# A change to a kernel

A Trainium2 kernel in Tile for eight cores. Each change is traced through the code before it is run; then its result is given, and at the end why.

## The inputs

From the reference program:

~~~python
D_MODEL = 1024
BATCH = 1
SEQ = 512
DEPTH = 1
DEC_BATCH = 1
DEC_SEQ = 256
PAST_LEN = 128
N_META = 16
HEAD_DIM = 64
N_HEADS = 8
N_KV = 2
GROUP = N_HEADS // N_KV
ATTN_WIDTH = N_HEADS * HEAD_DIM
KV_WIDTH = N_KV * HEAD_DIM
WINDOW = 128
BLOCK = 128
ROPE_THETA = 10000.0
HY_WIDTH = D_MODEL // 2
HY_ORDER = 2
HY_PROJ = (HY_ORDER + 1) * HY_WIDTH
SHORT_CONV = 3
FILT_EMB = 33
FILT_BANDS = (FILT_EMB - 1) // 2
FILT_HIDDEN = 64
FILT_OUT = 2 * HY_ORDER * HY_WIDTH
DECAY_TARGET = 1e-2
FAST_DECAY_PCT = 0.3
SLOW_DECAY_PCT = 1.5
N_EXPERTS = 16
CAPACITY_FACTOR = 2
D_EXPERT = 2048
EPS = 1e-6
IN_COLS = ATTN_WIDTH + 2 * KV_WIDTH + HY_PROJ + 2 * D_MODEL
SPLITS = [ATTN_WIDTH, ATTN_WIDTH + KV_WIDTH, ATTN_WIDTH + 2 * KV_WIDTH,
          ATTN_WIDTH + 2 * KV_WIDTH + HY_PROJ, ATTN_WIDTH + 2 * KV_WIDTH + HY_PROJ + D_MODEL]
kernel_name = 'hybrid_swa_hyena_ec_moe_encoder'
F32 = jnp.float32
~~~

The reference program's inputs, by name, type and shape, before any split over the cores:

~~~text
x_prompt: bfloat16 [1, 512, 1024]
x_sample: bfloat16 [1, 256, 1024]
meta_tokens: bfloat16 [16, 1024]
norm_mix_g: bfloat16 [1, 1024]
w_in: bfloat16 [1, 1024, 4352]
attn_sink: bfloat16 [1, 8]
hy_conv_w: bfloat16 [1, 3, 1536]
hy_conv_b: bfloat16 [1, 1536]
hy_filt_w1: bfloat16 [1, 33, 64]
hy_filt_b1: bfloat16 [1, 64]
hy_filt_w2: bfloat16 [1, 64, 64]
hy_filt_b2: bfloat16 [1, 64]
hy_filt_w3: bfloat16 [1, 64, 64]
hy_filt_b3: bfloat16 [1, 64]
hy_filt_freq: bfloat16 [1, 64]
hy_filt_wout: bfloat16 [1, 64, 2048]
hy_skip: bfloat16 [1, 2, 512]
w_attn_up: bfloat16 [1, 512, 1024]
w_hyena_up: bfloat16 [1, 512, 1024]
w_out: bfloat16 [1, 1024, 1024]
norm_ffn_g: bfloat16 [1, 1024]
w_router: bfloat16 [1, 1024, 16]
w_exp_gate: bfloat16 [1, 16, 1024, 2048]
w_exp_up: bfloat16 [1, 16, 1024, 2048]
w_exp_down: bfloat16 [1, 16, 2048, 1024]
norm_final_g: bfloat16 [1024]
~~~

## The kernel

This version passes the check below. Parts that the changes do not touch are left out, as marked.

~~~python
import math
import numpy as np
import ml_dtypes
from concourse import mybir
import concourse.bass as bass
A8 = ("core_a", "core_b", "hbm")
GROUPS = [list(range(8))]
BF = mybir.dt.bfloat16
FH = mybir.dt.float16
F32 = mybir.dt.float32
ALU = mybir.AluOpType
ACT = mybir.ActivationFunctionType
AX = mybir.AxisListType
LP, LS, L = 528, 272, 800
EPS = 1e-6
FSC = 16.0
WR = 18
WR2 = 10
def input_shard_spec():
    return {
        "w_exp_gate": (None, A8, None, None),
        "w_exp_up": (None, A8, None, None),
        "w_exp_down": (None, A8, None, None),
    }
def _tables():
    f16 = np.float16
    tb = {}
    def dft(n):
        om = 2.0 * np.pi * (np.arange(n) + 0.5) / (2 * n)
        ph = np.arange(n)[:, None] * om[None, :]
        fwd = np.stack([np.cos(ph), -np.sin(ph)], 1) / FSC
        inv = np.stack([np.cos(ph).T, -np.sin(ph).T], 1) * (FSC / n)
        return fwd, inv
# ... lines 34 to 45 left out
    def zfeat(n):
        t = (np.arange(n, dtype=np.float32) / np.float32(n - 1)).astype(np.float64)
        f = np.linspace(1e-4, 15, 16, dtype=np.float32).astype(np.float64)
        ang = (2.0 * math.pi / n) * np.arange(n)[:, None] * f[None]
        return t, np.concatenate([t[:, None], np.cos(ang), -np.sin(ang)], -1).T
# ... lines 51 to 67 left out
    c4 = np.tile(np.cos(ang), (4, 1)); s4 = np.tile(np.sin(ang), (4, 1))
# ... lines 69 to 71 left out
    for b in (0, 64):
        for m in range(32):
            rt[b + m + 32, b + m] = -1.0
            rt[b + m, b + m + 32] = 1.0
    qq = np.arange(128)[:, None]; kk = np.arange(128)[None, :]
    ml = np.where(kk >= qq, 0.0, -1e30); mr = np.where(kk <= qq, 0.0, -1e30)
    eye = np.eye(128)
    tb["c16"] = np.concatenate([eye, rt], 1).astype(f16)
    tb["cbf"] = np.concatenate([eye, ml, mr], 1).astype(ml_dtypes.bfloat16)
    r = np.arange(8)[None, :]; i = np.arange(100)[:, None]
    kt = np.where(i < 66, 1023 - (66 * r + i), 1023 - (34 * r + i - 66))
    tb["kt"] = kt.astype(np.int32).T.copy()
    sel = np.zeros((8, 96, 2, 100), ml_dtypes.bfloat16)
    for c in range(8):
# ... lines 86 to 95 left out
TILES = [(0, 0, 128), (0, 128, 128), (0, 256, 128), (1, 0, 128), (1, 144, 128), (1, 272, 128)]
def kernel(tc, ins, outs):
    with tc.nc.allow_non_contiguous_dma(reason="column and table loads"):
        _kernel(tc, ins, outs)
def _kernel(tc, ins, outs):
    nc = tc.nc
    V, S, G, T, SP = nc.vector, nc.scalar, nc.gpsimd, nc.tensor, nc.sync
    mm = T.matmul
# ... lines 104 to 106 left out
    W = {k: v for k, v in ins.items()}
# ... lines 108 to 110 left out
    with est:
        wring = est.enter_context(tc.sbuf_pool(name="wring", bufs=WR))
        keep = est.enter_context(tc.sbuf_pool(name="keep", bufs=1))
        dram = est.enter_context(tc.tile_pool(name="dram", bufs=1, space=bass.MemoryType.DRAM))
        psx = [None]
        cnt = [0]
        def ps(shape, dt=F32):
            cnt[0] += 1
            return psx[0].tile(shape, dt, name="ps%d" % cnt[0], tag="ps")
        def kt(shape, dt, name):
            return keep.tile(shape, dt, name=name)
        def xchg(out, in_, pat, kind, stream):
            with tc.collective(replica_groups=GROUPS, shared_outs=[out], sems=1, stream=stream) as cc:
                (recv,) = cc.sems
                inc = cc.remote_dma_broadcast_einops(out, in_, remote_sem=recv, **{kind: pat})
                cc.wait_inc(recv, inc, acquire=[out])
# ... lines 127 to 135 left out
        gffn = kt([100, 1024], BF, "gffn")
        gfin = kt([100, 1024], BF, "gfin")
        hown = kt([100, 1024], F32, "hown")
        aoa = kt([64, 8, 100], FH, "aoa")
        aoh = kt([128, 8, 100], FH, "aoh")
        gr = kt([128, 8, 200], FH, "gr")
        negh = kt([128, 8], F32, "negh")
        id16 = c16[:, 0:128]
        rot = c16[:, 128:256]
        idbf = cbf[:, 0:128]
        mskl = cbf[:, 128:256]
        mskr = cbf[:, 256:384]
        id32 = c32[:, 0:128]
        V.memset(negh[:], -0.5)
        early = contextlib.ExitStack()
        ep = early.enter_context(tc.sbuf_pool(name="early", bufs=1))
# ... lines 152 to 155 left out
        def pst(shape, dt=F32):
            cnt[0] += 1
            return psa.tile(shape, dt, name="pa%d" % cnt[0], tag="pa")
        def et(shape, dt, name):
            return ep.tile(shape, dt, name=name)
# ... lines 161 to 165 left out
        xt = fpool.tile([128, 7, 1024], BF, name="xt")
        xp, xs, meta = W["x_prompt"][0], W["x_sample"][0], W["meta_tokens"]
        R = et([16, 192], BF, "R")
        G.dma_start(out=R[0:3, :].rearrange("t (s c) -> t s c", s=3), in_=W["hy_conv_w"][0].rearrange("t (s c) -> t s c", s=3)[:, :, bass.ds(pid * 64, 64)])
        G.dma_start(out=R[3:4, :].rearrange("t (s c) -> t s c", s=3), in_=W["hy_conv_b"][0:1, :].rearrange("t (s c) -> t s c", s=3)[:, :, bass.ds(pid * 64, 64)])
        S.dma_start(out=R[8:16, 0:128], in_=W["norm_mix_g"][0].rearrange("(k p) -> k p", p=128))
        SP.dma_start(out=xt[0:16, 0, :], in_=meta[:, :])
# ... lines 173 to 175 left out
        S.dma_start(out=cbf[:], in_=tabs["cbf"][:, :])
        S.dma_start(out=c16[:], in_=tabs["c16"][:, :])
        SP.dma_start(out=xt[:, 1:3, :], in_=xp[0:256, :].rearrange("(i p) d -> p i d", p=128))
        was = wa[:].bitcast(BF)
        def ldw(c0, n, off):
            SP.dma_start(out=was[:, :, c0:c0 + n], in_=win[:, bass.ds(off, n)].rearrange("(k p) c -> p k c", p=128))
        ldw(128, 64, pid * 64)
        ldw(192, 64, grp * 64 + 512)
        ldw(256, 64, grp * 64 + 640)
        ldw(320, 64, pid * 64 + 1792)
        SP.dma_start(out=xt[:, 3:5, :], in_=xp[256:512, :].rearrange("(i p) d -> p i d", p=128))
        SP.dma_start(out=xt[:, 5:7, :], in_=xs[:, :].rearrange("(i p) d -> p i d", p=128))
# ... lines 188 to 192 left out
        SP.dma_start(out=fw1[:], in_=W["hy_filt_w1"][0])
        SP.dma_start(out=zc[:], in_=tabs["zc"][:, :])
# ... lines 195 to 210 left out
        SP.dma_start(out=cs[:], in_=tabs["cs"][:, :])
        for b in range(2):
            SP.dma_start(out=wo4[64 * b:64 * b + 64], in_=W["hy_filt_wout"][0].rearrange("h (q c) -> h q c", q=4)[:, :, bass.ds(pid * 64, 64)])
        SP.dma_start(out=dec[:], in_=tabs["dec"][bass.ds(pid, 1), :, :].rearrange("o p (i c) -> (o p) i c", i=7))
        SP.dma_start(out=snk[:], in_=W["attn_sink"][0:1, bass.ds(pid, 1)].to_broadcast([128, 1]))
        SP.dma_start(out=bsk[:, 0:3, :], in_=W["hy_conv_b"][0:1, :].rearrange("t (s c) -> t s c", s=3)[:, :, bass.ds(pid * 64, 64)].to_broadcast([128, 3, 64]))
        SP.dma_start(out=bsk[:, 3:5, :], in_=W["hy_skip"][0:1, :, bass.ds(pid * 64, 64)].to_broadcast([128, 2, 64]))
        ldw(0, 64, pid * 64 + 768)
        ldw(64, 64, pid * 64 + 1280)
        SP.dma_start(out=fp4[:], in_=tabs["fp4"][:, :, :])
        SP.dma_start(out=fs2[:], in_=tabs["fs2"][:, :, :])
        SP.dma_start(out=flp[0:16, :], in_=tabs["flp"][:, :])
        SP.dma_start(out=fls[64:80, :], in_=tabs["fls"][:, :])
        ldw(384, 128, pid * 128 + 2304)
        ldw(512, 128, pid * 128 + 3328)
        SP.dma_start(out=ip4[:], in_=tabs["ip4"][:, :, :])
        SP.dma_start(out=is2[:], in_=tabs["is2"][:, :, :])
        SP.dma_start(out=ilp[0:16, :], in_=tabs["ilp"][:, :])
        SP.dma_start(out=ils[64:80, :], in_=tabs["ils"][:, :])
        wup, wout = [], []
        for j in range(4):
            w = wring.tile([128, 2, 1024], BF, name="w", tag="w")
# ... lines 233 to 236 left out
        bm = dram.tile([2, 16, 1024], BF, name="bm")
        bs = dram.tile([2, 16, 1024], BF, name="bs")
        SP.dma_start(out=bm[0], in_=meta[:, :])
        SP.dma_start(out=bm[1], in_=xp[bass.ds(prev * 66 + later * 50, 16), :])
        SP.dma_start(out=bs[0], in_=meta[:, :])
        SP.dma_start(out=bs[1], in_=xs[bass.ds(prev * 34 + later * 18, 16), :])
        for j in range(4):
            w = wring.tile([128, 2, 1024], BF, name="w", tag="w")
            SP.dma_start(out=w[:], in_=W["w_out"][0, 256 * j:256 * j + 256, :].rearrange("(r p) d -> p r d", p=128))
            wout.append(w)
        SP.dma_start(out=c32[:], in_=tabs["c32"][:, :])
        SP.dma_start(out=io[:], in_=tabs["io"][:, :])
        SP.dma_start(out=ktab[:], in_=tabs["kt"][bass.ds(pid, 1), :].rearrange("o p -> p o"))
        SP.dma_start(out=sel[:], in_=tabs["sel"][bass.ds(pid, 1), :, :].rearrange("o p f -> (o p) f"))
        SP.dma_start(out=wr[:], in_=W["w_router"][0].rearrange("(k p) e -> p k e", p=128))
        SP.dma_start(out=res[0:16, :], in_=bm[bass.ds(later, 1)].rearrange("o r d -> (o r) d"))
        SP.dma_start(out=res[16:66, :], in_=xp[bass.ds(pid * 66, 50), :])
        SP.dma_start(out=res[66:82, :], in_=bs[bass.ds(later, 1)].rearrange("o r d -> (o r) d"))
        SP.dma_start(out=res[82:100, :], in_=xs[bass.ds(pid * 34, 18), :])
        SP.dma_start(out=gffn[:], in_=W["norm_ffn_g"][0:1, :].to_broadcast([100, 1024]))
        SP.dma_start(out=gfin[:], in_=W["norm_final_g"].rearrange("(o d) -> o d", o=1).to_broadcast([100, 1024]))
        wg, wu, wd = W["w_exp_gate"][0], W["w_exp_up"][0], W["w_exp_down"][0]
        NA0 = WR - 8
# ... lines 260 to 262 left out
        def wtile(shape):
            p = order[nload[0]] or ring2[0]
            nload[0] += 1
            return p.tile(shape, BF, name="w", tag="w")
        chain, hook = [], [None]
        DEPTH = 4
        def wload(out, in_):
            for h in range(2):
                wload1(out[:, 2 * h:2 * h + 2] if out.shape[1] == 4 else out[:, h:h + 1], in_[:, 2 * h:2 * h + 2] if out.shape[1] == 4 else in_[:, h:h + 1])
        def wload1(out, in_):
            d = SP.dma_start(out=out, in_=in_)
            if len(chain) >= DEPTH:
                tc.add_manual_dep(d.ins, chain[-DEPTH], mybir.DependencyInfo(mybir.DependencyClass.Sync, mybir.DependencyReason.DATA), reason="bounded weight queue")
            chain.append(d.ins.name)
        def load_gu(e, f, i):
            src, hh = (wg, wu)[i // 2], i % 2
            w = wtile([128, 4, 512])
            if hook[0] is not None:
                G.tensor_copy(out=w[0:1, 0, 0:1], in_=hook[0])
                G.tensor_copy(out=w[0:1, 2, 0:1], in_=hook[0])
            wload(w[:], src[e, 512 * hh:512 * hh + 512, 512 * f:512 * f + 512].rearrange("(k p) c -> p k c", p=128))
            return w
        def load_d(e, q):
            w = wtile([128, 2, 1024])
            if hook[0] is not None:
                G.tensor_copy(out=w[0:1, 0, 0:1], in_=hook[0])
                G.tensor_copy(out=w[0:1, 1, 0:1], in_=hook[0])
            wload(w[:], wd[e, 256 * q:256 * q + 256, :].rearrange("(k p) c -> p k c", p=128))
            return w
        plan = [x for e in range(2) for x in ([("g", e, f, i) for f in range(4) for i in range(4)] + [("d", e, q) for q in range(8)])]
        gu_tiles, d_tiles = {}, {}
        def load_next(n):
            for x in plan[:n]:
                if x[0] == "g":
                    gu_tiles.setdefault(x[1:3], []).append(load_gu(*x[1:]))
                else:
                    d_tiles[x[1:]] = load_d(*x[1:])
            del plan[:n]
        load_next(NA0)
        ssq = et([128, 7], F32, "ssq")
        rs = et([128, 7], F32, "rs")
        V.memset(ssq[:], 1.0)
        S.activation(out=rs[:, 6:7], in_=negh[:, 0:1], func=ACT.Sin)
        msq = et([128, 7], F32, "msq")
        colt = et([128, 20], F32, "colt")
        w1f = et([33, 64], F32, "w1f"); w2f = et([128, 2, 128], F32, "w2f")
        fc = et([128, 4], F32, "fc"); bbi = et([128, 3], F32, "bbi")
        XT = [(0, 16, 0), (1, 128, 16), (2, 128, 144), (3, 128, 272), (4, 128, 400), (5, 128, 544), (6, 128, 672)]
        def x_sq(i, n):
            junk = xnp.tile([128, 1024], BF, name="junk")
            if i % 2 == 0:
                S.activation(out=junk[:n], in_=xt[:n, i, :], func=ACT.Square, accum_out=ssq[:n, i:i + 1])
            else:
                V.scalar_tensor_tensor(out=junk[:n], in0=xt[:n, i, :], scalar=1.0, in1=xt[:n, i, :], op0=ALU.mult, op1=ALU.mult, accum_out=ssq[:n, i:i + 1])
        def x_rs(a, b):
            V.tensor_scalar(out=msq[:, a:b], in0=ssq[:, a:b], scalar1=1.0 / 1024, scalar2=EPS, op0=ALU.mult, op1=ALU.add)
            G.tensor_tensor(out=rs[:, a:b], in0=msq[:, a:b], in1=negh[:, a:b], op=ALU.pow)
        def x_t(i, n, c0):
            xn = xnp.tile([128, 1024], FH, name="xn")
            if i % 3 == 1:
                S.activation(out=xn[:n], in_=xt[:n, i, :], func=ACT.Copy, scale=rs[:n, i:i + 1])
            else:
                V.tensor_scalar(out=xn[:n], in0=xt[:n, i, :], scalar1=rs[:n, i:i + 1], scalar2=None, op0=ALU.mult)
            p = ps([128, 8, 128], FH)
            for k in range(8):
                T.transpose(p[:, k, :n], xn[:n, 128 * k:128 * k + 128], id16[:n, :n])
            ev = (S.copy, V.tensor_copy)[i % 2]
            ev(out=nT[:, :, c0:c0 + n], in_=p[:, :, :n])
            if i == 0:
                V.tensor_copy(out=nT[:, :, 528:544], in_=p[:, :, :16])
        def cols():
            pr = ps([128, 20], BF)
            T.transpose(pr[:, 0:16], R[0:16, 0:128], idbf[0:16, 0:16])
            T.transpose(pr[:, 16:20], R[0:4, 64:192], idbf[0:4, 0:4])
            V.tensor_copy(out=colt[:], in_=pr[:])
            V.tensor_copy(out=w1f[:], in_=fw1[:])
            V.tensor_copy(out=w2f[:], in_=fw2[:])
            V.tensor_scalar(out=fc[:, 0:1], in0=colt[:, 4:5], scalar1=1.0 / (2 * math.pi), scalar2=None, op0=ALU.mult)
            V.tensor_scalar(out=bbi[:], in0=colt[:, 5:8], scalar1=fc[:, 0:1], scalar2=None, op0=ALU.mult)
        MG = 12582912.0
        cur = None
        def layer(ly, cur):
            p = ps([128, 400])
            if ly == 0:
                mm(p[0:64], w1f[:], zc[:, 0:400], start=True, stop=True)
                mm(p[64:128], w1f[:], zc[:, 400:800], start=True, stop=True)
            else:
                mm(p[:], w2f[:, ly - 1, :], cur[:], start=True, stop=True)
            u = rp.tile([128, 400], F32, name="fu", tag="t1")
            kk = rp.tile([128, 400], F32, name="fk", tag="t2")
            V.tensor_scalar(out=u[:], in0=p[:], scalar1=fc[:, 0:1], scalar2=bbi[:, ly:ly + 1], op0=ALU.mult, op1=ALU.add)
            V.tensor_scalar(out=kk[:], in0=u[:], scalar1=MG, scalar2=MG, op0=ALU.add, op1=ALU.subtract)
            V.tensor_tensor(out=u[:], in0=u[:], in1=kk[:], op=ALU.subtract)
            cur = et([128, 400], FH if ly == 2 else F32, "fa%d" % ly)
            S.activation(out=cur[:], in_=u[:], func=ACT.Sin, scale=6.283185)
            return cur
        for a, b in ((0, 3), (3, 5), (5, 7)):
            for i, n, c0 in XT[a:b]:
                x_sq(i, n)
            x_rs(a, b)
        def wscale(c0, c1):
            for k in range(8):
                V.tensor_scalar(out=wa[:, k, c0:c1], in0=was[:, k, c0:c1], scalar1=colt[:, 8 + k:9 + k], scalar2=None, op0=ALU.mult)
        CH = ((0, 264), (264, 264), (528, 272))
        def proj1(c0, ci, evac):
            t0, tn = CH[ci]
            p = ps([128, 272])
            for k in range(8):
                mm(p[:, :tn], wa[:, k, c0:c0 + 128], nT[:, k, t0:t0 + tn], start=(k == 0), stop=(k == 7))
            evac(ci, t0, tn, p)
        def proj(c0, n, evac, st=False):
            for ci in range(3):
                proj1(c0, ci, evac)
                if st:
                    step()
# ... lines 378 to 381 left out
        def ev_qk(ci, t0, tn, p):
            (V.tensor_copy if ci % 2 else S.copy)(out=qk[:, t0:t0 + tn], in_=p[:, :tn])
        def ev_pad(u):
            def f(ci, t0, tn, p):
                d = 1 + t0 if ci < 2 else 531
                (S.copy if ci % 2 else V.tensor_copy)(out=u[:, d:d + tn], in_=p[:, :tn])
            return f
        cols()
# ... lines 390 to 408 left out
        def mt_(shape, dt, name):
            return mid.tile(shape, dt, name=name)
# ... lines 411 to 419 left out
        for ci, (t0, tn) in enumerate(CH):
            p = ps([128, 272])
            mm(p[:, :tn], rot, qk[:, t0:t0 + tn], start=True, stop=True)
            c0 = t0 if ci < 2 else 0
            a = rp.tile([128, 272], F32, name="ra", tag="t1"); b = rp.tile([128, 272], F32, name="rb", tag="t2")
            G.tensor_tensor(out=a[:, :tn], in0=qk[:, t0:t0 + tn], in1=cs[:, c0:c0 + tn], op=ALU.mult)
            V.tensor_tensor(out=b[:, :tn], in0=p[:, :tn], in1=cs[:, 528 + c0:528 + c0 + tn], op=ALU.mult)
            V.tensor_tensor(out=qr[:, t0:t0 + tn], in0=a[0:64, :tn], in1=b[0:64, :tn], op=ALU.add)
            V.tensor_tensor(out=kro[:, t0:t0 + tn], in0=a[64:128, :tn], in1=b[64:128, :tn], op=ALU.add)
        vt = mt_([128, 8, 64], FH, "vt")
        pv = ps([128, 8, 64], FH)
        VT = [(1 + 128 * i, 128) for i in range(4)] + [(513, 16), (531, 128), (659, 128), (787, 16)]
        for i, (u0, n) in enumerate(VT):
            T.transpose(pv[0:n, i, :], ud[0:64, u0:u0 + n], id16[0:64, 0:64])
        for (a, b, n) in ((0, 4, 128), (4, 5, 16), (5, 7, 128), (7, 8, 16)):
            S.copy(out=vt[0:n, a:b, :], in_=pv[0:n, a:b, :])
        snk32 = mt_([128, 1], F32, "snk32")
        V.tensor_copy(out=snk32[:], in_=snk[:])
        wsd = mt_([128, 2, 2, 128], FH, "wsd")
        G.memset(wsd[:], 0.0)
        for b in range(2):
            hb_ = slice(64 * b, 64 * b + 64)
            for q, op in ((0, ALU.add), (1, ALU.subtract)):
                V.tensor_tensor(out=wsd[hb_, b, q, :].rearrange("p (a c) -> p a c", a=2), in0=wo4[hb_, 0:2, :], in1=wo4[hb_, 2:4, :], op=op)
        hsd = mt_([128, 7, 256], FH, "hsd")
        G.memset(hsd[:, 6, :], 0.0)
        for i, (hb, c0, n) in enumerate(TILES + [(1, 128, 16), (0, 384, 16)]):
            idx, ob = (i, 0) if i < 6 else (6, 0 if i == 6 else 64)
            p = ps([128, 256])
            mm(p[ob:ob + n, :], cur[:, c0:c0 + n], wsd[:, hb].rearrange("p a b -> p (a b)"), start=True, stop=True)
            V.tensor_tensor(out=hsd[ob:ob + n, idx, :].rearrange("p (q c) -> p q c", q=4), in0=p[ob:ob + n, :].rearrange("p (q c) -> p q c", q=4),
                            in1=dec[ob:ob + n, idx, :].unsqueeze(1).to_broadcast([n, 4, 64]), op=ALU.mult)
        alin = mt_([64, 800], FH, "alin")
        asend = mt_([64, 8, 100], FH, "asend")
        def attention():
# ... lines 455 to 460 left out
            def scores(B):
# ... lines 462 to 464 left out
                if j > 0:
                    mm(p[:nq, 0:128], idbf[:, :nq], mskl, start=False, stop=True, skip_group_check=True)
                if khi > q0 + 128:
                    rr = khi - q0 - 128
                    o0 = q0 + 128 - klo
                    mm(p[:nq, o0:o0 + rr], idbf[:, :nq], mskr[:, :rr], start=False, stop=True, skip_group_check=True)
                st = ap_.tile([128, 8], F32, name="st")
                pe = B["pe"] = ap_.tile([128, 384], FH, name="pe")
                V.reduce_max(out=st[:nq, 0:1], in_=p[:nq, :nk], axis=AX.X)
                V.tensor_scalar(out=st[:nq, 1:2], in0=st[:nq, 0:1], scalar1=snk32[:nq, 0:1], scalar2=-1.0, op0=ALU.max, op1=ALU.mult)
                S.activation(out=pe[:nq, :nk], in_=p[:nq, :nk], func=ACT.Exp, bias=st[:nq, 1:2], accum_out=st[:nq, 2:3])
                S.activation(out=st[:nq, 3:4], in_=snk32[:nq, :], func=ACT.Exp, bias=st[:nq, 1:2])
                B["st"] = st
            def probs(B):
                nq, nk, j, st, pe = (B[x] for x in ("nq", "nk", "j", "st", "pe"))
                V.tensor_tensor(out=st[:nq, 4:5], in0=st[:nq, 2:3], in1=st[:nq, 3:4], op=ALU.add)
                V.reciprocal(out=st[:nq, 5:6], in_=st[:nq, 4:5])
                V.tensor_scalar(out=pe[:nq, :nk], in0=pe[:nq, :nk], scalar1=st[:nq, 5:6], scalar2=None, op0=ALU.mult)
                nkt, full = -(-nk // 128), nk // 128
                pt = pst([128, 3, 128], FH)
                ptb = B["ptb"] = ap_.tile([128, 3, 128], FH, name="ptb")
                for b in range(nkt):
                    kn = min(128, nk - 128 * b)
                    T.transpose(pt[:kn, b, :nq], pe[:nq, 128 * b:128 * b + kn], id16[:nq, :nq])
                if full:
                    (S.copy if j % 2 else V.tensor_copy)(out=ptb[:, 0:full, :nq], in_=pt[:, 0:full, :nq])
                if nkt > full:
                    kn = nk - 128 * full
                    V.tensor_copy(out=ptb[:kn, full:nkt, :nq], in_=pt[:kn, full:nkt, :nq])
            def values(B):
                nq, nk, ptb = B["nq"], B["nk"], B["ptb"]
                nkt = -(-nk // 128)
                po = pst([64, 128])
                for b in range(nkt):
                    kn = min(128, nk - 128 * b)
                    mm(po[:, :nq], vt[:kn, B["vb"] + b, :], ptb[:kn, b, :nq], start=(b == 0), stop=(b == nkt - 1))
                t0 = B["base"] + B["q0"]
                S.copy(out=alin[:, t0:t0 + nq], in_=po[:, :nq])
            nb = len(blocks)
            for i in range(nb + 3):
# ... lines 505 to 514 left out
            V.tensor_copy(out=asend[:, :, 66:100], in_=alin[:, 528:800].rearrange("p (s a) -> p s a", a=34))
            xchg(aoa[:], asend[:], A2A, "rearrange", "p")
            yield
        att = attention()
        def step(n=1):
            for _ in range(n):
                next(att, None)
# ... lines 522 to 528 left out
        ST = [(1 + 128 * i, 128, i, 0) for i in range(4)] + [(531, 128, 4, 0), (659, 128, 5, 0), (513, 16, 6, 0), (787, 16, 6, 64)]
        pz = [ps([128, 4, 128]), ps([128, 3, 128])]
        for (u0, n, idx, ob) in ST:
            o = pz[0][ob:ob + n, idx, :] if idx < 4 else pz[1][ob:ob + n, idx - 4, :]
            for t in range(3):
                mm(o, ua[:, u0 + t - 1:u0 + t - 1 + n], diag[:, t, :], start=(t == 0), stop=(t == 2))
        for (p0, n, z_, i0, i1) in ((0, 128, 0, 0, 4), (0, 128, 1, 4, 6), (0, 16, 1, 6, 7), (64, 16, 1, 6, 7)):
            V.tensor_tensor(out=zx[p0:p0 + n, i0:i1, :], in0=pz[z_][p0:p0 + n, i0 - 4 * z_:i1 - 4 * z_, :],
                            in1=bsk[p0:p0 + n, 0:2, :].rearrange("p a c -> p (a c)").unsqueeze(1).to_broadcast([n, i1 - i0, 128]), op=ALU.add)
        def fwd(out_sl, rhs_p, part):
            for ft in range(4):
# ... lines 540 to 558 left out
        for part in range(2):
            pa, pb = ps([128, 4, 128]), ps([128, 3, 128])
            fwd(lambda idx, p0, n: (pa[p0:p0 + n, idx, :] if idx < 4 else pb[p0:p0 + n, idx - 4, :]),
                lambda i, p0, n: hsd[p0:p0 + n, i, 128 * part:128 * part + 128], part)
            for o in range(2):
                sa, sb = pa[:, :, 64 * o:64 * o + 64], pb[:, :, 64 * o:64 * o + 64]
                if part == 0:
                    sk = bsk[:, 3 + o, :].unsqueeze(1)
                    V.tensor_tensor(out=kr[:, part, o, 0:4, :], in0=sa, in1=sk.to_broadcast([128, 4, 64]), op=ALU.add)
                    V.tensor_tensor(out=kr[:, part, o, 4:7, :], in0=sb, in1=sk.to_broadcast([128, 3, 64]), op=ALU.add)
                else:
                    S.copy(out=kr[:, part, o, 0:4, :], in_=sa)
                    S.copy(out=kr[:, part, o, 4:7, :], in_=sb)
        yt = [mt_([128, 2, 7, 64], FH, "yt%d" % o) for o in range(2)]
        def spectral(rhs_p, o):
            zr, zi = ps([128, 7, 64]), ps([128, 7, 64])
            fwd(lambda idx, p0, n: zr[p0:p0 + n, idx, :], rhs_p, 0)
            fwd(lambda idx, p0, n: zi[p0:p0 + n, idx, :], rhs_p, 1)
            a = rp.tile([128, 7, 64], F32, name="ca", tag="t1"); b = rp.tile([128, 7, 64], F32, name="cb", tag="t2")
            V.tensor_tensor(out=a[:], in0=zr[:], in1=kr[:, 0, o], op=ALU.mult)
            V.tensor_tensor(out=b[:], in0=zi[:], in1=kr[:, 1, o], op=ALU.mult)
            G.tensor_tensor(out=yt[o][:, 0], in0=a[:], in1=b[:], op=ALU.subtract)
            a = rp.tile([128, 7, 64], F32, name="ca", tag="t1"); b = rp.tile([128, 7, 64], F32, name="cb", tag="t2")
            V.tensor_tensor(out=a[:], in0=zr[:], in1=kr[:, 1, o], op=ALU.mult)
            V.tensor_tensor(out=b[:], in0=zi[:], in1=kr[:, 0, o], op=ALU.mult)
            G.tensor_tensor(out=yt[o][:, 1], in0=a[:], in1=b[:], op=ALU.add)
        spectral(lambda i, p0, n: zx[p0:p0 + n, i, 0:64], 0)
        wscale(384, 640)
        gsend = mt_([128, 8, 200], FH, "gsend")
        def ev_gate(g):
            def f(ci, t0, tn, p):
                if ci < 2:
                    o = gsend[:, 4 * ci:4 * ci + 4, 100 * g:100 * g + 66]
                    i_ = p[:, :264].rearrange("p (s a) -> p s a", a=66)
                else:
                    o = gsend[:, :, 100 * g + 66:100 * g + 100]
                    i_ = p[:, :272].rearrange("p (s a) -> p s a", a=34)
                S.activation(out=o, in_=i_, func=ACT.Tanh, scale=0.5)
            return f
        proj(384, 128, ev_gate(0), True)
        proj(512, 128, ev_gate(1), True)
        V.tensor_scalar(out=gsend[:], in0=gsend[:], scalar1=0.5, scalar2=0.5, op0=ALU.mult, op1=ALU.add)
        xchg(gr[:], gsend[:], A2A, "rearrange", "g")
        pc = ps([128, 7, 64])
        for (u0, n, idx, ob) in ST:
            o = pc[ob:ob + n, idx, :]
            first = True
            if idx < 4 or (idx == 6 and ob == 0):
                t0 = 128 * idx if idx < 4 else 512
                for ft in range(4):
                    for part in range(2):
                        mm(o, ip4[:, ft, 528 * part + t0:528 * part + t0 + n], yt[0][:, part, ft, :], start=first, stop=False); first = False
                for part in range(2):
                    mm(o, ilp[:, 528 * part + t0:528 * part + t0 + n], yt[0][:, part, 6, :], start=False, stop=(part == 1))
            else:
                t0 = 128 * (idx - 4) if idx < 6 else 256
                for ft in range(2):
                    for part in range(2):
# ... lines 617 to 624 left out
        for ci, (t0, tn) in enumerate(CH):
            p = ps([128, 272])
            u0 = 1 + t0 if ci < 2 else 531
            for t in range(3):
                mm(p[64:128, :tn], diag2[:, t, :], ud[:, u0 + t - 1:u0 + t - 1 + tn], start=(t == 0), stop=(t == 2))
            S.activation(out=x2[64:128, t0:t0 + tn], in_=p[64:128, :tn], func=ACT.Identity, bias=colt[64:128, 19:20])
        for ci, (t0, tn) in enumerate(CH):
            p = ps([128, 272])
            o = p[64:128, :tn]
            first = True
            if ci < 2:
# ... lines 636 to 640 left out
                V.tensor_tensor(out=hsend[64:128, 4 * ci:4 * ci + 4, 0:66], in0=o.rearrange("p (s a) -> p s a", a=66), in1=x2[64:128, t0:t0 + tn].rearrange("p (s a) -> p s a", a=66), op=ALU.mult)
            else:
                for ft in range(2):
                    for part in range(2):
# ... lines 645 to 648 left out
        step(99)
        xchg(aoh[64:128], hsend[64:128], A2A, "rearrange", "s")
        early.close()
        psx[0] = est.enter_context(tc.psum_pool(name="psq", bufs=8, reuse_waits="tile"))
        ring2[0] = est.enter_context(tc.sbuf_pool(name="wring2", bufs=WR2, reuse_waits="tile"))
        late = est.enter_context(tc.sbuf_pool(name="late", bufs=1, reuse_waits="tile"))
        lr = est.enter_context(tc.sbuf_pool(name="lrot", bufs=2, reuse_waits="tile"))
        load_next(24 - NA0)
        def warm(n):
            p = ps([128, 384])
            for _ in range(n):
                tc.keep_in_program_order(mm(p[:], idbf, cbf[:], start=True, stop=True))
        def lt(shape, dt, name):
            return late.tile(shape, dt, name=name)
        mt = lt([128, 8, 100], FH, "mt")
        st2 = lt([100, 24], F32, "st2")
        junk2 = lt([100, 1024], BF, "junk2")
        S.activation(out=junk2[:], in_=res[:], func=ACT.Square, accum_out=st2[:, 16:17])
        V.tensor_scalar(out=st2[:, 17:18], in0=st2[:, 16:17], scalar1=1.0 / 1024, scalar2=EPS, op0=ALU.mult, op1=ALU.add)
        G.tensor_tensor(out=st2[:, 18:19], in0=st2[:, 17:18], in1=negh[0:100, 0:1], op=ALU.pow)
        V.tensor_tensor(out=st2[:, 19:20], in0=st2[:, 17:18], in1=st2[:, 18:19], op=ALU.mult)
        tas = []
        for hf in range(2):
            pa = ps([128, 4, 100])
            for m in range(4):
                d0 = 128 * (4 * hf + m)
                for r in range(8):
                    mm(pa[:, m, :], wup[r // 2][0:64, r % 2, d0:d0 + 128], aoa[:, r, :], start=(r == 0), stop=(r == 7))
            ta = lr.tile([128, 4, 100], F32, name="ta", tag="t1")
            V.tensor_tensor(out=ta[:], in0=pa[:], in1=gr[:, 4 * hf:4 * hf + 4, 0:100], op=ALU.mult)
            tas.append(ta)
        for hf in range(2):
            ph = ps([128, 4, 100])
            for m in range(4):
                d0 = 128 * (4 * hf + m)
                for r in range(8):
                    mm(ph[:, m, :], wup[r // 2][64:128, r % 2, d0:d0 + 128], aoh[64:128, r, :], start=(r == 0), stop=(r == 7))
            th = late.tile([128, 4, 100], F32, name="th")
            V.scalar_tensor_tensor(out=th[:], in0=ph[:], scalar=FSC, in1=gr[:, 4 * hf:4 * hf + 4, 100:200], op0=ALU.mult, op1=ALU.mult)
            V.tensor_tensor(out=mt[:, 4 * hf:4 * hf + 4, :], in0=tas[hf][:], in1=th[:], op=ALU.add)
        hq = lt([100, 1024], FH, "hq")
        hnT = lt([128, 8, 100], FH, "hnT")
        po2 = [ps([100, 512]), ps([100, 512])]
        for d in range(2):
            sl = slice(512 * d, 512 * d + 512)
            for m in range(8):
                mm(po2[d][:], mt[:, m, :], wout[m // 2][:, m % 2, sl], start=(m == 0), stop=(m == 7))
        phn = [ps([128, 4, 100], FH), ps([128, 4, 100], FH)]
        for d in range(2):
            sl = slice(512 * d, 512 * d + 512)
            V.tensor_tensor(out=hown[:, sl], in0=po2[d][:], in1=res[:, sl], op=ALU.add)
            V.scalar_tensor_tensor(out=hq[:, sl], in0=hown[:, sl], scalar=st2[:, 18:19], in1=gffn[:, sl], op0=ALU.mult, op1=ALU.mult)
            for k in range(4):
                T.transpose(phn[d][:, k, :], hq[:, 512 * d + 128 * k:512 * d + 128 * k + 128], id16[:100, :100])
            S.activation(out=junk2[:, sl], in_=hown[:, sl], func=ACT.Square, accum_out=st2[:, d:d + 1])
            (S.copy if d == 0 else V.tensor_copy)(out=hnT[:, 4 * d:4 * d + 4], in_=phn[d][:])
        hn = late.tile([100, 1024], FH, name="hn", tag="hn")
        pl = ps([100, 16])
        for k in range(8):
            mm(pl[:], hnT[:, k, :], wr[:, k, :], start=(k == 0), stop=(k == 7))
        V.tensor_tensor(out=st2[:, 2:3], in0=st2[:, 0:1], in1=st2[:, 1:2], op=ALU.add)
        V.tensor_scalar(out=st2[:, 2:3], in0=st2[:, 2:3], scalar1=1.0 / 1024, scalar2=EPS, op0=ALU.mult, op1=ALU.add)
        G.tensor_tensor(out=st2[:, 3:4], in0=st2[:, 2:3], in1=negh[0:100, 0:1], op=ALU.pow)
        V.tensor_tensor(out=st2[:, 3:4], in0=st2[:, 3:4], in1=st2[:, 19:20], op=ALU.mult)
        aff = lt([100, 16], F32, "aff")
        V.reduce_max(out=st2[:, 8:9], in_=pl[:], axis=AX.X, negate=True)
        V.tensor_tensor(out=st2[:, 8:9], in0=st2[:, 8:9], in1=st2[:, 3:4], op=ALU.mult)
        S.activation(out=aff[:], in_=pl[:], func=ACT.Exp, scale=st2[:, 3:4], bias=st2[:, 8:9], accum_out=st2[:, 9:10])
        V.reciprocal(out=st2[:, 10:11], in_=st2[:, 9:10])
        V.tensor_scalar(out=hn[:, 0:512], in0=hq[:, 0:512], scalar1=st2[:, 3:4], scalar2=None, op0=ALU.mult)
        S.activation(out=hn[:, 512:1024], in_=hq[:, 512:1024], func=ACT.Copy, scale=st2[:, 3:4])
        I32 = mybir.dt.int32
        afk = lt([100, 8, 4], F32, "afk")
        aff3 = aff[:].rearrange("p (s e) -> p s e", e=2)
        V.tensor_scalar(out=afk[:, :, 0:2], in0=aff3, scalar1=st2[:, 10:11], scalar2=1e-30, op0=ALU.mult, op1=ALU.max)
        V.tensor_scalar(out=afk[:, :, 2:4].bitcast(I32), in0=afk[:, :, 0:2].bitcast(I32), scalar1=-1024, scalar2=None, op0=ALU.bitwise_and)
        keyo = lt([100, 8, 2], F32, "keyo")
        V.tensor_tensor(out=keyo[:].bitcast(I32), in0=afk[:, :, 2:4].bitcast(I32), in1=ktab[:].unsqueeze(2).to_broadcast([100, 8, 2]), op=ALU.bitwise_or)
        kp = lt([100, 96], BF, "kp")
        V.memset(kp[:], 0.0)
        kr1 = lt([100, 16], F32, "kr1")
        kv = keyo[:].rearrange("p s e -> p (s e)")
        V.tensor_copy(out=kp[:, 0:16], in_=kv)
        V.tensor_tensor(out=kr1[:], in0=kv, in1=kp[:, 0:16], op=ALU.subtract)
        V.tensor_copy(out=kp[:, 32:48], in_=kr1[:])
        V.tensor_tensor(out=kp[:, 64:80], in0=kr1[:], in1=kp[:, 32:48], op=ALU.subtract)
        pkt = ps([96, 100], BF)
        T.transpose(pkt[:], kp[:], idbf[:100, :100])
        kts = lt([96, 100], BF, "kts")
        V.tensor_copy(out=kts[:], in_=pkt[:])
        V.tensor_copy(out=afk[:, :, 2:4], in_=keyo[:])
        warm(5)
        ka = lt([96, 8, 100], BF, "ka")
        xchg(ka[:], kts[:], "R p f -> S p R f", "repeat", "k")
        af4 = lt([100, 8, 4], F32, "af4")
        xchg(af4[:], afk[:], A2A, "rearrange", "a")
        V.scalar_tensor_tensor(out=hn[0:1, 0:1], in0=kts[0:1, 0:1], scalar=0.0, in1=hn[0:1, 0:1], op0=ALU.mult, op1=ALU.add)
        hall = late.tile([100, 8, 1024], FH, name="hall", tag="big")
        xchg(hall[:], hn[:], "R p f -> S p R f", "repeat", "h")
        hook[0] = ka[0:1, 0, 0:1]
        load_next(4)
        hook[0] = None
        load_next(len(plan))
        af, key = af4[:, :, 0:2], af4[:, :, 2:4]
        ahl = lt([100, 8, 2, 2], BF, "ahl")
        V.tensor_copy(out=ahl[:, :, :, 0], in_=af)
        V.tensor_tensor(out=ahl[:, :, :, 1], in0=af, in1=ahl[:, :, :, 0], op=ALU.subtract)
        nkey = lt([100, 8, 2], F32, "nkey")
        V.tensor_scalar(out=nkey[:], in0=key, scalar1=-1.0, scalar2=None, op0=ALU.mult)
        PT = lt([100, 8, 2, 100], FH, "PT")
        PP = lt([100, 8, 2, 100], FH, "PP")
        PO = lt([100, 8, 200], FH, "PO")
        row = lt([100, 2, 528], F32, "row")
        V.memset(row[:], 0.0)
        rk = lt([100, 2, 8], F32, "rk")
        gs = lt([100, 2], F32, "gs")
        xe = [lt([128, 8, 100], FH, "xe%d" % e) for e in range(2)]
        def rows(e, pin):
            s_ = sel[:, 100 * e:100 * e + 100]
            pk = [ps([100, 264]), ps([100, 264]), ps([100, 272])]
            keep_ = tc.keep_in_program_order if pin else (lambda x: x)
            keep_(mm(pk[2][:].rearrange("p (r i) -> p r i", i=34), s_, ka[:, :, 66:100], start=True, stop=True))
            for h in range(2):
                keep_(mm(pk[h][:].rearrange("p (r i) -> p r i", i=66), s_, ka[:, 4 * h:4 * h + 4, 0:66], start=True, stop=True))
            S.copy(out=row[64:100, e, 0:272], in_=pk[2][64:100, :])
            V.tensor_copy(out=row[0:66, e, 0:264], in_=pk[0][0:66, :])
            S.copy(out=row[0:66, e, 264:528], in_=pk[1][0:66, :])
        def choose(e):
            for r in range(8):
                if r % 3 == 0:
                    cm = lr.tile([100, 528], BF, name="cm")
                    V.tensor_scalar(out=cm[:], in0=row[:, e, :], scalar1=key[:, r, e:e + 1], scalar2=None, op0=ALU.is_gt, op1=ALU.add, accum_out=rk[:, e, r:r + 1])
                else:
                    cm = lr.tile([100, 528], BF, name="cs_")
                    S.activation(out=cm[:], in_=row[:, e, :], func=ACT.Sign, bias=nkey[:, r, e:e + 1], accum_out=rk[:, e, r:r + 1])
            for r in range(8):
                V.tensor_scalar(out=PP[:, r, e, :], in0=io[:, 0:100] if r % 3 == 0 else io[:, 100:200], scalar1=rk[:, e, r:r + 1], scalar2=None, op0=ALU.is_equal)
        def gather(e):
            for h in range(2):
                p = ps([128, 4, 100])
                for kk in range(4):
                    k = 4 * h + kk
                    for r in range(8):
                        mm(p[:, kk, :], hall[:, r, 128 * k:128 * k + 128], PP[:, r, e, :], start=(r == 0), stop=(r == 7))
                (S.copy if h else V.tensor_copy)(out=xe[e][:, 4 * h:4 * h + 4, :], in_=p[:])
        def transposed(e):
            p = ps([100, 2])
            for r in range(8):
                mm(p[:], PP[:, r, e, :], ahl[:, r, e, :], start=(r == 0), stop=(r == 7))
            V.reduce_sum(out=gs[:, e:e + 1], in_=p[:], axis=AX.X)
            pp = ps([100, 8, 100], FH)
            for r in range(8):
                T.transpose(pp[:, r, :], PP[:, r, e, :], id16[:100, :100])
            (S.copy if e else V.tensor_copy)(out=PT[:, :, e, :], in_=pp[:])
        rows(0, False)
        choose(0)
        warm(7)
        gather(0)
        rows(1, True)
        choose(1)
        YE1 = [late.tile([100, 8, 512], BF, name="ye1%d" % d) for d in range(2)]
        for e in range(2):
            hid = late.tile([128, 16, 100], BF, name="hid")
            for f in range(4):
                tl = gu_tiles[e, f]
                pg, pu = ps([128, 4, 100]), ps([128, 4, 100])
                for pt_, base in ((pg, 0), (pu, 2)):
                    for c in range(4):
                        for k in range(8):
                            mm(pt_[:, c, :], tl[base + k // 4][:, k % 4, 128 * c:128 * c + 128], xe[e][:, k, :], start=(k == 0), stop=(k == 7))
                sg = lr.tile([128, 4, 100], F32, name="sg", tag="t1")
                S.activation(out=sg[:], in_=pg[:], func=ACT.Silu)
                V.tensor_tensor(out=hid[:, 4 * f:4 * f + 4, :], in0=pu[:], in1=sg[:], op=ALU.mult)
            if e == 0:
                gather(1)
                transposed(0)
                transposed(1)
                xchg(PO[:], PT[:].rearrange("p r e t -> p r (e t)"), A2A, "rearrange", "t")
            if e == 0:
                YE0 = late.tile([100, 8, 1024], BF, name="ye0", tag="big")
            pd = [ps([100, 512]), ps([100, 512])]
            ys = late.tile([100, 1024], BF, name="ys")
            for d in range(2):
                for q in range(8):
                    for kk in range(2):
                        mm(pd[d][:], hid[:, 2 * q + kk, :], d_tiles[e, q][:, kk, 512 * d:512 * d + 512], start=(q == 0 and kk == 0), stop=(q == 7 and kk == 1))
                o = ys[:, 512 * d:512 * d + 512]
                if d:
                    S.activation(out=o, in_=pd[d][:], func=ACT.Copy, scale=gs[:, e:e + 1])
                else:
                    V.tensor_scalar(out=o, in0=pd[d][:], scalar1=gs[:, e:e + 1], scalar2=None, op0=ALU.mult)
                if e:
                    xchg(YE1[d][:], o, "R p f -> S p R f", "repeat", "y1%d" % d)
            if e == 0:
                xchg(YE0[:], ys[:], "R p f -> S p R f", "repeat", "y0")
        pieces = ((0, 512), (512, 256), (768, 256))
        pf = [ps([100, n]) for _, n in pieces]
        for j, (c0, n) in enumerate(pieces):
            for r in range(8):
                mm(pf[j][:], PO[:, r, 0:100], YE0[:, r, c0:c0 + n], start=(r == 0), stop=False)
        fin = late.tile([100, 1024], BF, name="fin", tag="hn")
        hg = late.tile([100, 1024], F32, name="hg", tag="ys")
        for j, (c0, n) in enumerate(pieces):
            d, o = c0 // 512, c0 % 512
            sl = slice(c0, c0 + n)
            for r in range(8):
                mm(pf[j][:], PO[:, r, 100:200], YE1[d][:, r, o:o + n], start=False, stop=(r == 7))
            V.tensor_tensor(out=hown[:, sl], in0=pf[j][:], in1=hown[:, sl], op=ALU.add)
            S.activation(out=junk2[:, sl], in_=hown[:, sl], func=ACT.Square, accum_out=st2[:, 4 + j:5 + j])
            V.scalar_tensor_tensor(out=hg[:, sl], in0=hown[:, sl], scalar=32.0, in1=gfin[:, sl], op0=ALU.mult, op1=ALU.mult)
        V.scalar_tensor_tensor(out=st2[:, 7:8], in0=st2[:, 4:5], scalar=1024.0 * EPS, in1=st2[:, 5:6], op0=ALU.add, op1=ALU.add)
        V.tensor_tensor(out=st2[:, 7:8], in0=st2[:, 7:8], in1=st2[:, 6:7], op=ALU.add)
        G.tensor_tensor(out=st2[:, 11:12], in0=st2[:, 7:8], in1=negh[0:100, 0:1], op=ALU.pow)
        V.tensor_scalar(out=fin[:, 0:576], in0=hg[:, 0:576], scalar1=st2[:, 11:12], scalar2=None, op0=ALU.mult)
        S.activation(out=fin[:, 576:1024], in_=hg[:, 576:1024], func=ACT.Copy, scale=st2[:, 11:12])
        fall = late.tile([100, 8, 1024], BF, name="fall", tag="big")
        xchg(fall[0:66], fin[0:66], "R p f -> S p R f", "repeat", "f")
        xchg(fall[66:100], fin[66:100], "R p f -> S p R f", "repeat", "f2")
        SP.dma_start(out=outs[0][0, 50:512, :].rearrange("(r i) d -> i r d", i=66), in_=fall[0:66, 1:8, :])
        S.dma_start(out=outs[0][0, 0:50, :], in_=fall[16:66, 0, :])
        SP.dma_start(out=outs[1][0, 18:256, :].rearrange("(r i) d -> i r d", i=34), in_=fall[66:100, 1:8, :])
        S.dma_start(out=outs[1][0, 0:18, :], in_=fall[82:100, 0, :])
~~~

## The check

Each version is built for the chip and then run in the instruction-level simulator with its race detector on. The run must end, and the outputs must be finite and agree with the reference within bounds. A version can fail by a data race, a semaphore race, a deadlock, NaN or inf, wrong values, a read of memory that it has not written, or a refusal by the build. The simulator fills memory that was never written with NaN and refuses most reads of bytes that still belong to an earlier tile. Tile gives a tile its slot at its first write; tiles of one tag take their slots in the order in which the code first writes them, while other ready work may be reordered; a deadlock over slots is found when the kernel is built. The race detector takes semaphore waits and drains, with what follows from them, as order. Queue order serves between TensorE's matmuls and transposes, except in the row-tile case below; on another engine it does not order a compute instruction's write after an earlier compute instruction's read, whatever the distance. It also counts as data races, when nothing orders them, two engines on one PSUM bank and 32-partition quadrant, reads included; two matmuls from different row tiles of one tiling mode into one bank and quadrant; and two Pool instructions in which different Q7 cores both read or both write the same 16 partitions, the cores being counted from each operand's start partition. A wait on an engine's compute instruction covers its earlier compute instructions. Most reads of SBUF or PSUM bytes last written under another tensor's name are refused, padding included.

## Change 1, to the kernel above

~~~diff
--- before.py
+++ after.py
@@ -806,7 +806,7 @@
         gather(0)
         rows(1, True)
         choose(1)
-        YE1 = [late.tile([100, 8, 512], BF, name="ye1%d" % d) for d in range(2)]
+        YE1 = [late.tile([100, 8, 512], BF, name="ye1%d" % d, tag="ye1%d" % d) for d in range(2)]
         for e in range(2):
             hid = late.tile([128, 16, 100], BF, name="hid")
             for f in range(4):
@@ -826,19 +826,33 @@
                 xchg(PO[:], PT[:].rearrange("p r e t -> p r (e t)"), A2A, "rearrange", "t")
             if e == 0:
                 YE0 = late.tile([100, 8, 1024], BF, name="ye0", tag="big")
-            pd = [ps([100, 512]), ps([100, 512])]
             ys = late.tile([100, 1024], BF, name="ys")
-            for d in range(2):
+            yT = late.tile([128, 8, 100], BF, name="yT")
+            py = [ps([128, 4, 100]), ps([128, 4, 100])]
+            def down(m):
                 for q in range(8):
                     for kk in range(2):
-                        mm(pd[d][:], hid[:, 2 * q + kk, :], d_tiles[e, q][:, kk, 512 * d:512 * d + 512], start=(q == 0 and kk == 0), stop=(q == 7 and kk == 1))
-                o = ys[:, 512 * d:512 * d + 512]
-                if d:
-                    S.activation(out=o, in_=pd[d][:], func=ACT.Copy, scale=gs[:, e:e + 1])
-                else:
-                    V.tensor_scalar(out=o, in0=pd[d][:], scalar1=gs[:, e:e + 1], scalar2=None, op0=ALU.mult)
+                        mm(py[m // 4][:, m % 4, :], d_tiles[e, q][:, kk, 128 * m:128 * m + 128], hid[:, 2 * q + kk, :], start=(q == 0 and kk == 0), stop=(q == 7 and kk == 1))
+            def back(d):
+                V.tensor_copy(out=yT[:, 4 * d:4 * d + 2], in_=py[d][:, 0:2])
+                S.copy(out=yT[:, 4 * d + 2:4 * d + 4], in_=py[d][:, 2:4])
+            def turn(d):
+                pt = ps([100, 512], BF)
+                for m in range(4):
+                    T.transpose(pt[:, 128 * m:128 * m + 128], yT[:, 4 * d + m, :], idbf)
+                V.tensor_scalar(out=ys[:, 512 * d:512 * d + 512], in0=pt[:], scalar1=gs[:, e:e + 1], scalar2=None, op0=ALU.mult)
                 if e:
-                    xchg(YE1[d][:], o, "R p f -> S p R f", "repeat", "y1%d" % d)
+                    xchg(YE1[d][:], ys[:, 512 * d:512 * d + 512], "R p f -> S p R f", "repeat", "y1%d" % d)
+            for m in range(4):
+                down(m)
+            back(0)
+            down(4)
+            down(5)
+            turn(0)
+            down(6)
+            down(7)
+            back(1)
+            turn(1)
             if e == 0:
                 xchg(YE0[:], ys[:], "R p f -> S p R f", "repeat", "y0")
         pieces = ((0, 512), (512, 256), (768, 256))
@@ -846,25 +860,33 @@
         for j, (c0, n) in enumerate(pieces):
             for r in range(8):
                 mm(pf[j][:], PO[:, r, 0:100], YE0[:, r, c0:c0 + n], start=(r == 0), stop=False)
-        fin = late.tile([100, 1024], BF, name="fin", tag="hn")
-        hg = late.tile([100, 1024], F32, name="hg", tag="ys")
+        hg = late.tile([100, 1032], BF, name="hg", tag="hn")
+        hg32 = hg[:].bitcast(F32)
+        SQ = (0, 513, 514)
+        fall = late.tile([100, 8, 1032], BF, name="fall", tag="big")
         for j, (c0, n) in enumerate(pieces):
             d, o = c0 // 512, c0 % 512
             sl = slice(c0, c0 + n)
             for r in range(8):
                 mm(pf[j][:], PO[:, r, 100:200], YE1[d][:, r, o:o + n], start=False, stop=(r == 7))
             V.tensor_tensor(out=hown[:, sl], in0=pf[j][:], in1=hown[:, sl], op=ALU.add)
-            S.activation(out=junk2[:, sl], in_=hown[:, sl], func=ACT.Square, accum_out=st2[:, 4 + j:5 + j])
-            V.scalar_tensor_tensor(out=hg[:, sl], in0=hown[:, sl], scalar=32.0, in1=gfin[:, sl], op0=ALU.mult, op1=ALU.mult)
-        V.scalar_tensor_tensor(out=st2[:, 7:8], in0=st2[:, 4:5], scalar=1024.0 * EPS, in1=st2[:, 5:6], op0=ALU.add, op1=ALU.add)
-        V.tensor_tensor(out=st2[:, 7:8], in0=st2[:, 7:8], in1=st2[:, 6:7], op=ALU.add)
-        G.tensor_tensor(out=st2[:, 11:12], in0=st2[:, 7:8], in1=negh[0:100, 0:1], op=ALU.pow)
-        V.tensor_scalar(out=fin[:, 0:576], in0=hg[:, 0:576], scalar1=st2[:, 11:12], scalar2=None, op0=ALU.mult)
-        S.activation(out=fin[:, 576:1024], in_=hg[:, 576:1024], func=ACT.Copy, scale=st2[:, 11:12])
-        fall = late.tile([100, 8, 1024], BF, name="fall", tag="big")
-        xchg(fall[0:66], fin[0:66], "R p f -> S p R f", "repeat", "f")
-        xchg(fall[66:100], fin[66:100], "R p f -> S p R f", "repeat", "f2")
-        SP.dma_start(out=outs[0][0, 50:512, :].rearrange("(r i) d -> i r d", i=66), in_=fall[0:66, 1:8, :])
-        S.dma_start(out=outs[0][0, 0:50, :], in_=fall[16:66, 0, :])
-        SP.dma_start(out=outs[1][0, 18:256, :].rearrange("(r i) d -> i r d", i=34), in_=fall[66:100, 1:8, :])
-        S.dma_start(out=outs[1][0, 0:18, :], in_=fall[82:100, 0, :])
+            S.activation(out=junk2[:, sl], in_=hown[:, sl], func=ACT.Square, accum_out=hg32[:, SQ[j]:SQ[j] + 1])
+            V.scalar_tensor_tensor(out=hg[:, 2 + c0:2 + c0 + n], in0=hown[:, sl], scalar=32.0, in1=gfin[:, sl], op0=ALU.mult, op1=ALU.mult)
+            a, b = ((0, 514), (514, 770), (770, 1030))[j]
+            xchg(fall[:, :, a:b], hg[:, a:b], "R p f -> S p R f", "repeat", "f%d" % j)
+        f32v = fall[:].rearrange("p r f -> p (r f)").bitcast(F32).rearrange("p (r f) -> p r f", r=8)
+        fr = late.tile([100, 3, 8], F32, name="fr")
+        V.scalar_tensor_tensor(out=fr[:, 0, :], in0=f32v[:, :, SQ[0]], scalar=1024.0 * EPS, in1=f32v[:, :, SQ[1]], op0=ALU.add, op1=ALU.add)
+        V.tensor_tensor(out=fr[:, 1, :], in0=fr[:, 0, :], in1=f32v[:, :, SQ[2]], op=ALU.add)
+        G.tensor_tensor(out=fr[:, 2, :], in0=fr[:, 1, :], in1=negh[0:100, :], op=ALU.pow)
+        foh = [late.tile([100, 4, 1024], BF, name="fo%d" % h, tag="ye1%d" % h) for h in range(2)]
+        for r in range(8):
+            (V.tensor_scalar(out=foh[r // 4][:, r % 4, :], in0=fall[:, r, 2:1026], scalar1=fr[:, 2, r:r + 1], scalar2=None, op0=ALU.mult) if r not in (2, 5)
+             else S.activation(out=foh[r // 4][:, r % 4, :], in_=fall[:, r, 2:1026], func=ACT.Copy, scale=fr[:, 2, r:r + 1]))
+            if r == 0:
+                SP.dma_start(out=outs[0][0, 0:50, :], in_=foh[0][16:66, 0, :])
+                SP.dma_start(out=outs[1][0, 0:18, :], in_=foh[0][82:100, 0, :])
+            if r in (3, 7):
+                a = r - 2 if r == 3 else 4
+                SP.dma_start(out=outs[0][0, 66 * a - 16:66 * r + 50, :].rearrange("(r i) d -> i r d", i=66), in_=foh[r // 4][0:66, a % 4:r % 4 + 1, :])
+                SP.dma_start(out=outs[1][0, 34 * a - 16:34 * r + 18, :].rearrange("(r i) d -> i r d", i=34), in_=foh[r // 4][66:100, a % 4:r % 4 + 1, :])
~~~

### Trace

1. The diff, in order:
 - `YE1` gains tags `ye10`, `ye11`.
 - `pd` gives way to `py` (two `[128, 4, 100]` PSUM tiles) plus `yT` `[128, 8, 100]` BF. `down` makes the weights stationary, `back` copies PSUM to `yT`, and `turn` transposes into `pt` `[100, 512]` BF and scales by `gs` into `ys`.
 - `fin` goes. `hg` becomes `[100, 1032]` BF under tag `hn`, with F32 view `hg32`. `fall` becomes `[100, 8, 1032]`, allocated earlier.
 - Each of three pieces is sent on its own stream `f0`..`f2`, the squares riding along. The norm is finished on the receiver in `fr`, and `foh` (tags `ye10`, `ye11`) feeds the output DMAs.

2. `down(m)`: out `py[m // 4][:, m % 4, :]` is `[128, 100]`, stationary `d_tiles[e, q][:, kk, 128*m:...]` is `[128, 128]`, moving `hid[:, 2*q+kk, :]` is `[128, 100]`, the last two BF.
 - Contraction runs over hidden row 256q + 128kk + p, as in the removed matmuls. m=0 covers columns 0..127, m=4 covers 512..639, m=7 covers 896..1023.
 - Each bank holds 4·100·4 = 1600 bytes, under 2048.
 - Could `start` of group m=1 spoil group m=0? The Trainium skill says a first matmul clears the bits over the bank, not the data; group 0 has had all sixteen matmuls by then. The order m=0..7 never holds two groups open in one bank, and the transposes between go to `pt`, another bank.

3. `back(d)`: `V.tensor_copy` reads `py[d][:, 0:2]` and `S.copy` reads `py[d][:, 2:4]`, one bank, all quadrants. Nothing in the data orders them, and the check counts reads. Are they concurrent? Both access one tile, and Tile serializes any same-bank pair from two engines within a tensor, so a wait is emitted between the two. `back(0)` beside `down(4)` touches `py[0]` and `py[1]`, different banks. `back(1)` comes after `down(7)`: its `S.copy` depends on it by data, and its `V.tensor_copy` by the same-bank serialization.

4. `turn(d)`: each transpose takes `yT[:, 4d+m, :]` `[128, 100]` with identity `idbf` `[128, 128]` into `pt[:, 128m:128m+128]` `[100, 128]`, BF to BF.
 - Every run is 128 two-byte elements starting at a multiple of 256 bytes, so the skill's pairwise-word rule for two-byte transposes puts each element at its own address.
 - `yT` is written in full for d: columns 4d, 4d+1 by V and 4d+2, 4d+3 by S.
 - `V.tensor_scalar` reads PSUM BF and writes SBUF, which is legal. `gs[:, e]` is per token, and tokens lie on the partitions of `pt`.
 - For e=1 the send takes `ys[:, 0:512]` after `turn(0)`; `turn(1)` writes the other half. In e=1 the first `ys` write waits for the release of the e=0 tile, whose last reader is the `y0` send.

5. PSUM slots, eight of tag `ps`. The order of first writes per expert tail is `py[0]`, `py[1]` (at `down(4)`), `pt` of d=0, `pt` of d=1, then after e=1 `pf[0..2]`: seven tiles. Each old tile has a reader issued earlier than the new writer. `pf` remains open as before, with no later allocation. No cycle. Weight slots: each `d_tiles` entry was held until the second d pass and is now held until `down(7)`, so its release depends on nothing later.

6. Tag slots and space. `ys` shrinks from 4096 (old `hg`) to 2048; `yT` adds 1600, `fr` 96, `big` 128, `hn` about 32: net about −192 bytes per partition. `foh[h]` is 4·1024·2 = 8192, equal to `YE1[d]`.
 - `foh[0]` is first written at r=0, `foh[1]` at r=4. Both are after the `pf` matmuls that read `YE1`, and data passes through `fall` from those matmuls.
 - `fall` reuses the `big` slot after `YE0`, whose readers are the first `pf` loop, in code before the send. Peers' writes are gated by the collective on `shared_outs`, the same construct already used on this slot.

7. Columns of `hg`. `hg32` index 0 is BF columns 0,1; 513 is 1026,1027; 514 is 1028,1029. Payload lies at 2+c0.
 - j=0 sends 0:514: its squares and 512 values.
 - j=1 sends 514:770: 256 values; its squares are at 1026, outside this piece.
 - j=2 sends 770:1030: 256 values (to 1026), then squares of j=1 and j=2.
 - Columns 1030 and 1031 are never written; does anything read them? `f32v` takes indices 0, 513, 514 only, and payload reads stop at 1026. No unwritten byte is read.
 - Writes for j=1 start at 514 and do not touch bytes the first send reads.

8. The F32 view: 8·1032 BF becomes 4128 F32, split by r=8 into 516 per row, so `f32v[:, r, 513]` is BF column 1026 of row r. The element address 2064·r + 2052 is a multiple of 4. `accum_out` lands in an F32 view, so no low-precision accumulation arises there.

9. Could the low half of an F32 square, carried by a BF transfer, look like NaN? Its 16 bits can have an all-ones exponent. The send is BF to BF with no cast, so it moves bytes; compute instructions read those bytes only as F32. Whether a finiteness test inspects a DMA's payload is not shown. This is a residual risk, not a found fault.

10. Arithmetic: `fr[:, 0]` = (s0 + 1024·EPS) + s1, `fr[:, 1]` adds s2, and `pow` with `negh[0:100, :]` `[100, 8]` = −0.5. Times 32 this is (mean+EPS)^−0.5. Row r of `fall` holds core r's rows and sums, so `fr[:, 2, r]` matches. `hg` and `yT` add BF roundings, about 2^-9 relative each, the same size as the existing BF steps.

11. Outputs. r=0: rows 0:50 from partitions 16:66, and 0:18 from 82:100. r=3: a=1, rows 50:248 = 3·66 from slots 1:4, and 18:120 = 3·34. r=7: a=4, rows 248:512 = 4·66 from slots 0:4, and 120:256 = 4·34. All rows are covered once. V and S (r=2, 5) write separate rows of `foh`, and the DMAs depend on them through Tile.

12. The three sends write strided slices `fall[:, :, a:b]`, where earlier destinations were contiguous per partition. Dim 0 still carries the partitions and each row run is contiguous: 1028, 512 and 520 bytes. The slices are disjoint, and `acquire=[out]` covers each before `fr` reads. One more stream is used than before; no limit is shown.

13. Weighing: no fault follows from the printed lines. The riskiest new access is `back`'s pair of reads of one bank by V and S, closed by Tile's same-bank serialization; next is the F32 squares inside a BF transfer, closed by columns 1026..1029 all being written before the last send. Forecast: it should pass, with the strided remote destinations and a finiteness test on raw payload as remaining doubts.

Verdict before the run: it passes the check (chance of passing: 75 in 100).

### Result

The version produced NaN or inf.

~~~text
concourse.bass_interp.WorkerFailure: Worker process crashed during simulation: 2 (exit code 1), 5 (exit code 1), 6 (exit code 1)
Worker 2 raised bass_rust.NonfiniteError: hg_2859 has 1 nan elements, 0.0019455252918287938%
(The other workers' errors are in this exception's `raised`, and on stderr.)
~~~

## Trying a fix

Step 9's doubt is the fault: 1 of hg_2859's elements is 0.0019455% of 51400 = 100·514, the `f0` source `hg[:, 0:514]`, so column 0 or 1, likely a square's low half, reads as NaN in BF. `f2` carries two more; both need finite BF pairs.

~~~diff
--- before.py
+++ after.py
@@ -862,6 +862,5 @@
                 mm(pf[j][:], PO[:, r, 0:100], YE0[:, r, c0:c0 + n], start=(r == 0), stop=False)
         hg = late.tile([100, 1032], BF, name="hg", tag="hn")
-        hg32 = hg[:].bitcast(F32)
-        SQ = (0, 513, 514)
+        SQ = (0, 1026, 1028)
         fall = late.tile([100, 8, 1032], BF, name="fall", tag="big")
         for j, (c0, n) in enumerate(pieces):
@@ -871,12 +870,15 @@
                 mm(pf[j][:], PO[:, r, 100:200], YE1[d][:, r, o:o + n], start=False, stop=(r == 7))
             V.tensor_tensor(out=hown[:, sl], in0=pf[j][:], in1=hown[:, sl], op=ALU.add)
-            S.activation(out=junk2[:, sl], in_=hown[:, sl], func=ACT.Square, accum_out=hg32[:, SQ[j]:SQ[j] + 1])
+            S.activation(out=junk2[:, sl], in_=hown[:, sl], func=ACT.Square, accum_out=st2[:, 4 + j:5 + j])
+            V.tensor_copy(out=hg[:, SQ[j]:SQ[j] + 1], in_=st2[:, 4 + j:5 + j])
+            V.tensor_tensor(out=hg[:, SQ[j] + 1:SQ[j] + 2], in0=st2[:, 4 + j:5 + j], in1=hg[:, SQ[j]:SQ[j] + 1], op=ALU.subtract)
             V.scalar_tensor_tensor(out=hg[:, 2 + c0:2 + c0 + n], in0=hown[:, sl], scalar=32.0, in1=gfin[:, sl], op0=ALU.mult, op1=ALU.mult)
             a, b = ((0, 514), (514, 770), (770, 1030))[j]
             xchg(fall[:, :, a:b], hg[:, a:b], "R p f -> S p R f", "repeat", "f%d" % j)
-        f32v = fall[:].rearrange("p r f -> p (r f)").bitcast(F32).rearrange("p (r f) -> p r f", r=8)
         fr = late.tile([100, 3, 8], F32, name="fr")
-        V.scalar_tensor_tensor(out=fr[:, 0, :], in0=f32v[:, :, SQ[0]], scalar=1024.0 * EPS, in1=f32v[:, :, SQ[1]], op0=ALU.add, op1=ALU.add)
-        V.tensor_tensor(out=fr[:, 1, :], in0=fr[:, 0, :], in1=f32v[:, :, SQ[2]], op=ALU.add)
+        V.scalar_tensor_tensor(out=fr[:, 0, :], in0=fall[:, :, 0], scalar=1024.0 * EPS, in1=fall[:, :, 1], op0=ALU.add, op1=ALU.add)
+        for c in (1026, 1027, 1028):
+            V.tensor_tensor(out=fr[:, 0, :], in0=fr[:, 0, :], in1=fall[:, :, c], op=ALU.add)
+        V.tensor_tensor(out=fr[:, 1, :], in0=fr[:, 0, :], in1=fall[:, :, 1029], op=ALU.add)
         G.tensor_tensor(out=fr[:, 2, :], in0=fr[:, 1, :], in1=negh[0:100, :], op=ALU.pow)
         foh = [late.tile([100, 4, 1024], BF, name="fo%d" % h, tag="ye1%d" % h) for h in range(2)]
~~~

Each sum now travels as a rounded BF value and its BF remainder, both finite, and the receiver adds all six. About 16 bits of each sum survive, ample for the norm. Message sizes, tiles and slots stay the same; `st2[:, 4:7]` served this purpose before. The new column reads and writes follow the idiom of `ahl`. What remains is a second fault behind the first, in the three strided sends or in the output tiles. Chance of passing: 82 in 100.

The patched version passed the check.

The pass shows that the simulator met no operand that it refused as nonfinite and that the outputs stayed within bounds; the patched version was not run on a chip. The patch removes the fault that the check reported, since every payload element is now a true BF number; it mends no wrong value, because the receiver of the first version read the sums only as F32. It gives up exact fp32 sums and adds two Vector instructions per piece and three adds on the receiver. No run tested its hunks apart. A separate F32 exchange of the sums, as for `afk`, would be another place.

## Why change 1 failed

The run decides the rule here: the simulator judges the elements of most operands, a transfer's included, in the dtype in which they are read. Before the change the squares stayed in F32 `st2`, and `fin` carried rounded BF values. Only the simulator's check objects, and nothing printed makes the transfer wrong on a chip: a BF to BF transfer casts nothing, the Trainium skill makes the default DMA operation a memcpy, and the sums are computed from only as F32.

The trace in hindsight. Step 9 reached the mechanism, then set it aside: "Whether a finiteness test inspects a DMA's payload is not shown. This is a residual risk, not a found fault." The check lists NaN or inf as a failure beside the finite outputs, and `xchg` reads `hg` as BF. The step also formed no odds. On each core 100 partitions times three squares give 300 raw low halves, 2400 over the eight cores. If their bits are spread evenly, about one in 256 has an all-ones exponent, so a NaN on some core is nearly certain.

Step 13 then closed "the F32 squares inside a BF transfer" by columns 1026..1029 being written. Being written says nothing about how the bits read as BF, and that list omits columns 0 and 1, which hold the square in the first piece.

In the unchanged kernel the F32 data that is exchanged, `afk`, travels from an F32 tile into an F32 tile, and the BF sends carry true BF values. That contrast was printed. The pass of the patched version agrees with the slot, shape and row counts in the other steps.

To carry over. When a change packs fp32 values into a 16-bit tile and moves them under the 16-bit view, ask whether each half is a finite number in that dtype, and estimate how often a low half has an all-ones exponent over all partitions and cores.
